# A change to a kernel

A Trainium2 kernel in raw Bass. Each change is traced through the code before it is run; then its result is given, and at the end why.

## The inputs

From the reference program:

~~~python
D_MODEL = 1024
BATCH = 1
SEQ = 256
DEPTH = 2
D_MIX = D_MODEL
CONV_W = D_MIX // 4
CONV_K = 31
POOL_W = D_MIX // 4
POOL_WINDOWS = (2, 4, 8, 16)
POOL_G = 4
POOL_GW = POOL_W // POOL_G
HEAD_DIM = 64
ATTN_W = D_MIX // 2
N_HEADS = ATTN_W // HEAD_DIM
IDX_HEADS = 4
IDX_DIM = 64
TOPK_MAX = 256
Q_BLOCK = 128
ROPE_THETA = 10000.0
PLE_DIM = 256
EPS = 1e-6
SPLITS = (CONV_W, CONV_W, CONV_W,
          POOL_W, POOL_W,
          ATTN_W, ATTN_W, ATTN_W, ATTN_W,
          IDX_HEADS * IDX_DIM, IDX_DIM, IDX_HEADS)
D_IN = 3 * CONV_W + 2 * POOL_W + 4 * ATTN_W + IDX_HEADS * IDX_DIM + IDX_DIM + IDX_HEADS
CTX_LEN = 256
GRID_W = 64
NEG_INF = -1e30
GLA_HEADS = 6
GLA_DK = 32
GLA_DV = 64
GLA_LOWRANK = 16
GLA_TAU = 16.0
GLA_CHUNK = 16
ROPE_BASE = 10000.0
SC_WIDTH = 256
SC_GROUPS = 4
NA_HEADS = 6
NA_DH = 64
NA_WIN_ROWS = 8
NA_WIN_COLS = 16
FFN_DIM = 2816
GLA_QK = GLA_HEADS * GLA_DK
GLA_V = GLA_HEADS * GLA_DV
NA_W = NA_HEADS * NA_DH
_drawn_inputs = setup_inputs
def setup_inputs(seed=0):
    out = dict(first_inputs(seed))
    for name, value in second_inputs(seed + 1).items():
        if name != "x":
            out[name + "_2"] = value
    return out
def setup_inputs(seed=0):
    import zlib
    import numpy as np
    out = dict(_drawn_inputs(seed))
    spreads = {}
    factors = {'conv_dw_b': 4.73,
     'conv_ln_b': 8.0,
     'conv_pw_b': 5.814,
     'pool_b': 6.271,
     'gla_wg2_fw_2': 2.916,
     'gla_bg_fw_2': 8.0,
     'gla_wg2_bw_2': 2.872,
     'gla_bg_bw_2': 8.0,
     'gla_norm_g_2': 6.386,
     'sc_conv_b_2': 8.0,
     'na_rpb_2': 64.0,
     'ffn_conv_b_2': 7.119,
     'norm_ffn_g_2': 2.962}
    for name, (base, spread) in spreads.items():
        noise = np.random.default_rng([zlib.crc32(name.encode()), seed]).standard_normal(out[name].shape)
        drawn = base * np.exp(spread * noise) if base else spread * noise
        out[name] = __import__('jax').numpy.asarray(drawn.astype(out[name].dtype))
    for name, factor in factors.items():
        out[name] = (out[name] * factor).astype(out[name].dtype)
    return out
~~~

## The kernel

This version passes the check below. Parts that the changes do not touch are left out, as marked.

~~~python
from contextlib import ExitStack
import numpy as np
import concourse.bass as bass
from concourse import mybir
F32 = mybir.dt.float32
F32R = mybir.dt.float32r
ALU = mybir.AluOpType
ACT = mybir.ActivationFunctionType
AX_X = mybir.AxisListType.X
P = 128
T = 256
TC = 512
TT = T // P
NTOK = TC // P
D = 1024
KS = D // P
DEPTH = 2
UNIT = 1024
EPS = 1e-6
# ... lines 20 to 36 left out
CTX_SUMS_AT = 6
# ... lines 38 to 49 left out
FT = FFN // P
# ... lines 51 to 91 left out
def stream():
    widths, native, beside = [], [], []
    def add(ws, unsplit=False):
# ... lines 95 to 135 left out
def layout(names):
    out, at = {}, 0
    for name, n in names:
# ... lines 139 to 145 stand in the diff
def build(nc, ws, prm, crep, cc, c1, c2, xt, ptin, mat1, wgp, nab, out):
    with ExitStack() as ctx:
        sems = {}
        def S(name):
            if name not in sems:
                sems[name] = ctx.enter_context(nc.semaphore(name))
            return sems[name]
        def sb(stack, name, shape, dt=F32):
            return stack.enter_context(nc.sbuf_tensor(name, shape, dt))
        X = sb(ctx, "X", [P, KS, TC])
# ... lines 156 to 159 left out
        WLO = sb(ctx, "WLO", [P, SPL, UNIT], F32R)
        CST = sb(ctx, "CST", [P, NCC])
        PRM = sb(ctx, "PRM", [P, NPC])
        MOD = sb(ctx, "MOD", [P, DEPTH, 48, 2])
        GM = sb(ctx, "GM", [P, KS, 2])
# ... lines 165 to 170 stand in the diff
            return CST[:, a:a + n]
# ... lines 172 to 201 left out
        MS1 = sb(st, "MS1", [P, 4, T])
# ... lines 203 to 220 left out
        GS = sb(mix, "GS", [P, 4, 24])
# ... lines 222 to 245 left out
        TB2 = sb(st, "TB2", [P, KS, TC])
# ... lines 247 to 255 left out
        bank = [ctx.enter_context(nc.psum_tensor(f"bank{i}", [P, 512], F32)) for i in range(8)]
# ... lines 257 to 310 left out
            def nth(self, name, k=1):
                self.seen[name] = self.seen.get(name, 0) + k
                return self.seen[name]
# ... lines 314 to 321 left out
        def ends_pair(it, uc=False):
# ... lines 323 to 352 left out
        def _(pool):
# ... lines 354 to 377 left out
            for l in range(DEPTH):
# ... lines 379 to 383 left out
                nt = 4 if l < DEPTH - 1 else 2
# ... lines 385 to 416 left out
        def _(pe):
# ... lines 418 to 446 left out
                                           cst("sel")[:, 0:2 * tiles], start=True, stop=True)
# ... lines 448 to 527 left out
            def first_values():
# ... lines 529 to 547 left out
                units = {}
# ... lines 549 to 564 left out
            def half_sums(c, sq):
                b, last = 4 + c, sq.shape[1] - 1
                if b in held:
                    pe.wait_ge(*held[b])
                if c == 0:
# ... lines 570 to 576 stand in the diff
                                               start=(k == 0 and t == 0), stop=(k == last and t == TT - 1))
                ins.then_inc(S("ms_ready"), 1)
                read_by(b, "ms_eps")
            def half_spread(c):
                b = 4 + c
                pe.wait_ge(S("r_tok"), me.nth("r_tok"))
# ... lines 583 to 586 left out
                ins.then_inc(S("r_spread"), 1)
                if c == 1:
                    held[4] = held[5] = (S("t_ready"), me.nth("t_ready", 2 * KS))
            def last_tile_by_halves(slabs, rhs, sq, spread_at):
                units, b0 = [], me.next_tile()
# ... lines 592 to 614 left out
            def pair_by_halves():
# ... lines 616 to 621 left out
                for i, (s, c) in enumerate(HALF_ORDER):
# ... lines 623 to 626 left out
                    given = ("l_split", "x_split")[c]
# ... lines 628 to 638 left out
            def values_by_halves():
                def part(u, c, done, between=None):
                    hi, lo = units[u]
                    given = ("l_split", "x_split")[c]
# ... lines 643 to 660 left out
                units = {}
# ... lines 662 to 681 left out
            def stats_behind(m, n, sq):
                if m < KS - 1:
                    return
# ... lines 685 to 696 stand in the diff
                ins.then_inc(S("ms_ready"), 1)
                read_by(4, "ms_eps")
            def attention(items, score, p, pt_bank, out, uc=False, between=None):
# ... lines 700 to 722 left out
                                ins = nc.tensor.transpose(bank[b][:, c0 + k * P:c0 + (k + 1) * P], p[:, j % 3, e, k * P:(k + 1) * P], cst("ident"))
# ... lines 724 to 761 left out
            def spread_scales(given, done, n=TT):
                pe.wait_ge(S(given), me.nth(given))
                pe.wait_ge(*held[4])
                for t in range(n):
                    ins = nc.tensor.transpose(bank[4][:, t * P:(t + 1) * P], GR[:, 3, t:t + 1].broadcast_to([P, P]), cst("ident"))
                ins.then_inc(S(done), 1)
# ... lines 768 to 883 left out
                        ins = nc.tensor.matmul(bank[b][:, 0:T], cst("ones256"), src[:, k, :], start=(k == 0), stop=(k == 1))
# ... lines 885 to 965 left out
            for l in range(DEPTH):
                uc = l < DEPTH - 1
                n, rhs = (TC, x_all) if uc else (T, x_lat)
                seqs = 2 if uc else 1
# ... lines 970 to 1031 left out
                            ins = nc.tensor.transpose(bank[b][:, k * P:(k + 1) * P], KX[:, j, k * P:(k + 1) * P], cst("ident"))
# ... lines 1033 to 1119 left out
                            ins = nc.tensor.matmul(bank[4][:, 6 * i + 2 * k:6 * i + 2 * k + 2], OM[:, k, i * P:(i + 1) * P], cst("blk2"),
                                                   start=True, stop=True)
# ... lines 1122 to 1210 left out
                for m in range(KS):
# ... lines 1212 to 1219 stand in the diff
                for m in range(KS - 1 if uc else KS):
                    fm(FT, n, lambda s: (HHI[:, s, 0:n], HLO[:, s, 0:n]), "wo_freed", "hid_split" if m == 0 else None)
                if uc:
# ... lines 1223 to 1227 left out
        def _(act):
            me = Side(act, "act")
            split = 0
            def A(out, in_, func=ACT.Copy, **kw):
                return nc.scalar.activation(out, in_, func, **kw)
# ... lines 1233 to 1243 left out
            def rest(n=1):
                for _ in range(n):
                    me.u += 1
                    split_to(me.u + AHEAD)
# ... lines 1248 to 1255 left out
            def shift_hi(l, n, shift, rests=()):
                for s in range(KS):
                    if s in rests:
                        rest()
                    for c in range(n // T):
                        w = slice(c * T, (c + 1) * T)
                        act.wait_ge(S("t_ready"), me.nth("t_ready"))
                        A(NHI[:, s, w], TB2[:, s, w], ACT.Identity, bias=MOD[:, l, shift + s, c:c + 1]).then_inc(S("xh_ready"), 1)
            def copy_rows(b, tiles=1):
# ... lines 1265 to 1267 left out
                    act.wait_ge(S("cols_ready"), me.nth("cols_ready"))
# ... lines 1269 to 1282 stand in the diff
                    if i == sq_at:
                        act.wait_ge(S("wo_freed"), me.nth("wo_freed"))
                        A(sq[:, sq.shape[1] - 1, T:TC], X[:, KS - 1, T:TC], ACT.Square).then_inc(S("sq_ready"), 1)
                    if i in rests:
                        rest()
# ... lines 1288 to 1294 stand in the diff
            def residual(n, units, sq, halves=False):
                ring = sq.shape[1]
                for m in range(KS + 2):
                    if halves and m == KS + 1:
# ... lines 1299 to 1311 stand in the diff
                            act.wait_ge(S("sq_used"), 2 * summed[0] + (m - 4) // 2)
                        k = min(KS, ring) - 2 + m - KS
                        A(sq[:, k, 0:n], X[:, m - 2, 0:n], ACT.Square).then_inc(S("sq_ready"), 1)
                summed[0] += 1
                me.tile += KS
            def unscaled_hi(l, s):
                A(NHI[:, s, 0:T], X[:, s, 0:T], ACT.Identity, scale=prm_col(f"norm{l}", s)).then_inc(S("xh_ready"), 1)
            def split_hi(n, src, o, given, slabs=range(KS), first=0):
                for s in slabs:
                    act.wait_ge(S(given), me.nth(given))
# ... lines 1322 to 1351 left out
            for l in range(DEPTH):
                if l == 0:
                    for k in range(KS // 2):
                        act.wait_ge(S(f"ld_x{k}"), 16)
                        for s in (2 * k, 2 * k + 1):
                            unscaled_hi(l, s)
# ... lines 1358 to 1364 stand in the diff
                for s in range(KS):
                    if s in (2, 5, 7):
                        rest()
# ... lines 1368 to 1371 left out
                    if s == 0:
                        act.wait_ge(S("r_spread"), l + 1)
                        A(MS1[:, 3, :], bank[4][:, 0:T]).then_inc(S("r_copied"), 1)
                    act.wait_ge(S("t_ready"), me.nth("t_ready"))
                    A(NHI[:, s, T:TC], Y1[:, s, :]).then_inc(S("xh_ready"), 1)
                act.wait_ge(S("r_tok"), me.nth("r_tok"))
                for t in range(TT):
                    made_values(t, TT)
                    A(V1[:, t, :], bank[6 + t][:], ACT.Identity, scale=GR[:, 3, t:t + 1]).then_inc(S("v_freed"), 1)
# ... lines 1381 to 1399 left out
                def beside(t):
                    if t == 2:
                        for qt in range(TT):
                            act.wait_ge(S("wi_ready"), me.nth("wi_ready"))
                            A(WI[:, qt, :], bank[6 + qt][:, 64:64 + IDXH]).then_inc(S("wi_freed"), 1)
                    if l > 0 and t == 0:
                        act.wait_ge(S("ld_ctx"), 16)
                    if l > 0 and 1 <= t <= 4:
                        A(PL[:, 2 * t - 2:2 * t, :], X[:, 2 * t - 2:2 * t, T:TC], ACT.Square).then_inc(S("csq_ready"), 1)
# ... lines 1409 to 1418 left out
                for t in range(UNDIVIDED):
# ... lines 1420 to 1422 left out
                    A(Z[:, t, :], Z[:, t, :], ACT.Identity, bias=prm_col(f"bin{l}", t)).then_inc(S("z_freed"), 1)
                    beside(t)
                for t in range(UNDIVIDED, NZ1):
# ... lines 1426 to 1430 left out
                    A(Z[:, t, :], bank[t % 4 if t < ATTEND_FROM - 1 else t % 2][:, 0:T], ACT.Identity,
                      bias=prm_col(f"bin{l}", t)).then_inc(S("z_freed"), 1)
# ... lines 1433 to 1435 left out
                    if t == ROW_GROUP_AT - 1:
# ... lines 1437 to 1443 stand in the diff
# ... lines 1444 to 1477 left out
                    if t == 23:
                        act.wait_ge(S("pv_done"), 8 * l + 8)
                        out(1)
# ... lines 1481 to 1487 stand in the diff
# ... lines 1488 to 1491 left out
                rest()
# ... lines 1493 to 1504 left out
                for m in range(2):
                    act.wait_ge(S("pw_ready"), me.nth("pw_ready"))
                    A(CT[:, m, :], bank[6 + m][:, 0:T], ACT.Identity, bias=prm_col(f"pwb{l}", m)).then_inc(S("pw_freed"), 1)
                split_hi(T, CT, 0, "y_ready", range(2))
                for m in range(KS):
                    rest()
                    if m >= 1:
                        act.wait_ge(S("wo_freed"), me.nth("wo_freed"))
                        A(ZH[:, m - 1, :], X[:, m - 1, 0:T]).then_inc(S("xh_ready"), 1)
                act.wait_ge(S("wo_freed"), me.nth("wo_freed"))
                A(ZH[:, KS - 1, :], X[:, KS - 1, 0:T]).then_inc(S("xh_ready"), 1)
                me.tile += KS
                for m in range(KS + 2):
# ... lines 1518 to 1527 left out
                    if l > 0 and m < KS:
# ... lines 1529 to 1535 stand in the diff
            me.seen["z_freed"] = NZ1 * DEPTH
            for l in range(DEPTH):
                uc = l < DEPTH - 1
                n = TC if uc else T
                seqs = 2 if uc else 1
# ... lines 1541 to 1658 left out
                for k in range(3):
                    act.wait_ge(S("gpv_done"), me.nth("gpv_done"))
# ... lines 1661 to 1667 stand in the diff
                            A(NHI[:, 3 + k, 0:n], ZB[:, Z2["scx"] + k, 0:n]).then_inc(S("xh_ready"), 1)
# ... lines 1669 to 1679 left out
                softmax(items2(uc), L2, PT2, ST2, 1.0, done2, False, end_of_gated)
# ... lines 1681 to 1687 stand in the diff
                    if p < FT:
                        for w in range(2):
# ... lines 1690 to 1693 left out
                            A(CF[:, w, p % 3, 0:n], bank[me.next_tile()][:, 0:n], ACT.Identity,
                              bias=prm_col(f"fb{l}", j), scale=prm_col(f"fw{l}", 2 * FT + j)).then_inc(S("centre_ready"), 1)
# ... lines 1696 to 1701 left out
                    if p >= 2:
                        act.wait_ge(S("hid_ready"), me.nth("hid_ready"))
# ... lines 1704 to 1710 stand in the diff
            V = nc.vector
# ... lines 1712 to 1722 left out
            def rest(n=1):
                for _ in range(n):
                    me.u += 1
                    split_to(me.u + AHEAD)
# ... lines 1727 to 1743 stand in the diff
                at = min(2 * (m - 5), sq.shape[1] - 2)
                dve.wait_ge(S("sq_ready"), me.nth("sq_ready", 2 if m == KS - 2 else 1))
                if m == KS - 1:
                    dve.wait_ge(S("sq_used"), me.nth("sq_used"))
# ... lines 1748 to 1763 stand in the diff
                V.tensor_tensor(Y1[:, 0:2, :], Y1[:, 0:2, :], Y1[:, 2 * k:2 * k + 2, :], ALU.add).then_inc(S("sq_sum"), 1)
                dve.wait_ge(S("sq_sum"), me.nth("sq_sum"))
            def divide(l, t):
                dve.wait_ge(S("unit_done"), (4 + NZ1 + 2 + 2 * KS) * l + 4 + t + 1)
                V.tensor_tensor(Z[:, t, :], bank[t][:, 0:T], MS1[:, 3, :], ALU.mult).then_inc(S("zr_ready"), 1)
# ... lines 1769 to 1772 left out
            def split_lo(n, src, o, done, slabs=range(KS)):
                for s in slabs:
                    dve.wait_ge(S("xh_ready"), me.nth("xh_ready"))
                    V.tensor_tensor(NLO[:, s, o:o + n], src[:, s, 0:n], NHI[:, s, o:o + n].bitcast(F32), ALU.subtract).then_inc(S(done), 1)
# ... lines 1777 to 1833 left out
            for l in range(DEPTH):
                if l == 0:
                    dve.wait_ge(S("ld_gain"), 16)
                    for k in range(KS // 2):
                        for s in (2 * k, 2 * k + 1):
                            unscaled_lo(l, s)
                        split_to((1, 1, 2, 2)[k])
# ... lines 1841 to 1849 stand in the diff
                    if s in (2, 5, 7):
                        rest()
                    if s == 0:
                        dve.wait_ge(S("r_copied"), l + 1)
                    if s < KS:
                        V.scalar_tensor_tensor(Y1[:, s, :], X[:, s, 0:T], prm_col(f"norm{l}", s), MS1[:, 3, :],
                                               ALU.mult, ALU.mult).then_inc(S("t_ready"), 1)
# ... lines 1857 to 1897 left out
                        V.tensor_tensor(sc, sc, causal, ALU.add).then_inc(S("dve_chain"), 1)
# ... lines 1899 to 1905 left out
                        V.tensor_scalar(MB[:, qt, 0:nk], sc, -2.0e38, -1.0e30, ALU.is_gt, ALU.mult).then_inc(S("dve_chain"), 1)
                        dve.wait_ge(S("dve_chain"), me.nth("dve_chain"))
                        V.tensor_tensor(MB[:, qt, 0:nk], MB[:, qt, 0:nk], causal, ALU.add).then_inc(S("dve_chain"), 1)
# ... lines 1909 to 1951 left out
                for t in range(NZ1):
                    if t == NZ1 - 1:
                        dve.wait_ge(S("cstat_ready"), me.nth("cstat_ready"))
                        V.tensor_tensor(CV[:], CV[:], bc(bank[4][:, 0:T], 2), ALU.subtract).then_inc(S("xc_ready"), 1)
# ... lines 1956 to 1962 left out
                    if t not in (0, NZ1 - 2):
                        rest()
                    if t == ROW_GROUP_AT + 1:
                        modulation(5, 2)
                    if l > 0 and t == CTX_SUMS_AT - 1:
                        dve.wait_ge(S("csq_ready"), KS // 2)
# ... lines 1969 to 1979 stand in the diff
# ... lines 1980 to 2010 left out
                me.seen["z_freed"] = zb + NZ1
                def lows(src, slabs, first):
                    for m in slabs:
                        dve.wait_ge(S("xh_ready"), me.nth("xh_ready"))
# ... lines 2015 to 2023 stand in the diff
# ... lines 2024 to 2031 left out
                if l > 0:
# ... lines 2033 to 2035 left out
                    V.tensor_tensor(GF[:], GM[:, :, 0], prm_col("fin1", 0, KS), ALU.mult).then_inc(S("gf_made"), 1)
                    dve.wait_ge(S("rc_copied"), 1)
                me.tile += KS
                for m in range(KS):
# ... lines 2040 to 2043 left out
                    V.tensor_tensor(X[:, m, 0:T], X[:, m, 0:T], bank[me.next_tile()][:, 0:T], ALU.add).then_inc(S("wo_freed"), 1)
# ... lines 2045 to 2053 left out
                for m in range(KS):
                    rest()
                    dve.wait_ge(S("gate_freed"), me.nth("gate_freed"))
                    V.tensor_tensor(PL[:, m, :], PL[:, m, :], SG[:, m % 2, :], ALU.mult).then_inc(S("dve_chain"), 1)
                    dve.wait_ge(S("dve_chain"), me.nth("dve_chain"))
                    V.tensor_tensor(X[:, m, 0:T], X[:, m, 0:T], PL[:, m, :], ALU.add).then_inc(S("x_new"), 1)
# ... lines 2060 to 2070 left out
                    unscaled_lo(1, KS - 1)
# ... lines 2072 to 2083 stand in the diff
            for s in range(KS + 1):
                if s == 6:
                    rest()
                if s < KS:
                    V.scalar_tensor_tensor(TB2[:, s, 0:T], X[:, s, 0:T], GF[:, s:s + 1], bank[4][:, 0:T],
                                           ALU.mult, ALU.mult).then_inc(S("t_ready"), 1)
                if s >= 1:
                    dve.wait_ge(S("xh_ready"), me.nth("xh_ready"))
                    dve.wait_ge(S("t_ready"), me.nth("t_ready"))
# ... lines 2093 to 2097 left out
            def modulate(l, n, gain, shift, scale, rests=()):
                seqs = n // T
                V.scalar_tensor_tensor(GM[:, :, 0:seqs], MOD[:, l, scale:scale + KS, 0:seqs], 1.0, bl(prm_col(gain, 0, KS), seqs),
                                       ALU.add, ALU.mult).then_inc(S("dve_chain"), 1)
                dve.wait_ge(S("dve_chain"), me.nth("dve_chain"))
# ... lines 2103 to 2109 stand in the diff
                    dve.wait_ge(S("xh_ready"), me.nth("xh_ready"))
                    dve.wait_ge(S("t_ready"), me.nth("t_ready"))
                    return V.scalar_tensor_tensor(NLO[:, s, w], TB2[:, s, w], MOD[:, l, shift + s, c:c + 1],
                                                  NHI[:, s, w].bitcast(F32), ALU.add, ALU.subtract)
                for s in range(KS + 1):
                    if s in rests:
                        rest()
                    if s < KS:
                        scaled(s, 0)
                    if s >= 1:
                        for c in range(seqs):
# ... lines 2121 to 2126 stand in the diff
                V.scalar_tensor_tensor(X[:, KS - 1, T:TC], bank[6][:, 0:T], MOD[:, l, gate + KS - 1, 1:2], X[:, KS - 1, T:TC],
                                       ALU.mult, ALU.add).then_inc(S("wo_freed"), 1)
            tile_end = [0]
            def modulate_by_halves(l, gain, shift, scale, before, beside_hidden, residual_at, root_at, rests, split_at=None):
                V.scalar_tensor_tensor(GM[:], MOD[:, l, scale:scale + KS, :], 1.0, bl(prm_col(gain, 0, KS), 2),
                                       ALU.add, ALU.mult).then_inc(S("dve_chain"), 1)
                dve.wait_ge(S("dve_chain"), me.nth("dve_chain"))
# ... lines 2134 to 2142 stand in the diff
                                           bank[4 + c][:, 0:T], ALU.mult, ALU.mult).then_inc(S("t_ready"), 1)
                def low(i):
# ... lines 2145 to 2147 left out
                    dve.wait_ge(S("t_ready"), me.nth("t_ready"))
# ... lines 2149 to 2160 left out
                dve.wait_ge(S("r_spread"), me.nth("r_spread"))
                for i in range(2 * KS + 1):
# ... lines 2163 to 2172 left out
                    if i == KS - 2:
                        low(i - 1)
                        dve.wait_ge(S("r_spread"), me.nth("r_spread"))
# ... lines 2176 to 2180 left out
                    if i >= 1:
# ... lines 2182 to 2190 stand in the diff
                                               ALU.mult, ALU.add).then_inc(S("wo_lat"), 1)
                        continue
# ... lines 2193 to 2199 stand in the diff
                        w = slice(c * T, (c + 1) * T)
                        ins = V.scalar_tensor_tensor(X[:, m, w], b[:, w], MOD[:, l, gate + m, c:c + 1], X[:, m, w],
# ... lines 2202 to 2206 left out
            for l in range(DEPTH):
                uc = l < DEPTH - 1
                n = TC if uc else T
                seqs = 2 if uc else 1
                nt = 2 * seqs
# ... lines 2212 to 2227 left out
                    V.tensor_tensor(a, a, x, ALU.mult).then_inc(S("dve_chain"), 1)
                    dve.wait_ge(S("dve_chain"), me.nth("dve_chain"))
                    w = [prm_col(f"scw{l}", 2 * tap + k) for tap in range(3)]
                    V.tensor_scalar(x, a, w[1], prm_col(f"scbias{l}", k), ALU.mult, ALU.add).then_inc(S("dve_chain"), 1)
                    dve.wait_ge(S("dve_chain"), me.nth("dve_chain"))
                    a, y = seq(a, n), seq(x, n)
                    V.scalar_tensor_tensor(y[:, :, 1:], a[:, :, :-1], w[0], y[:, :, 1:], ALU.mult, ALU.add).then_inc(S("dve_chain"), 1)
                    dve.wait_ge(S("dve_chain"), me.nth("dve_chain"))
                    V.scalar_tensor_tensor(y[:, :, :-1], a[:, :, 1:], w[2], y[:, :, :-1], ALU.mult, ALU.add).then_inc(S("dve_chain"), 1)
# ... lines 2237 to 2298 left out
                def keep_own_heads():
# ... lines 2300 to 2310 left out
                    V.tensor_tensor(SZ[:, 1536:1920].rearrange("p (q v) -> p q v", v=P)[:, kinds, :],
                                    bank[6][:, 0:384].rearrange("p (q v) -> p q v", v=P)[:, kinds, :],
                                    bc(c2v("bd2"), 1 + seqs), ALU.mult).then_inc(S("sz_ready"), 1)
                def masks(i):
# ... lines 2315 to 2325 left out
                    last = across(bank[4][:], 4)
                    V.tensor_tensor(across(two, 2), last[:, :, 0:2, :], mask("maskf", 2), ALU.mult)
                    V.tensor_tensor(across(OM[:, 2, 0:T], 2), last[:, :, 2:4, :], mask("maskb", 2), ALU.mult).then_inc(S("am_read"), 1)
# ... lines 2329 to 2332 left out
                def output(k):
                    z = ZB[:, Z2["r"] + k, 0:n]
# ... lines 2335 to 2343 stand in the diff
                    V.tensor_tensor(z, z, bank[O_BANK[k]][:, 0:n], ALU.mult).then_inc(S("yo_ready"), 1)
# ... lines 2345 to 2397 left out
                for i in range(nt):
                    masks(i)
# ... lines 2400 to 2409 stand in the diff
                    if i == 3:
# ... lines 2411 to 2514 left out
def constants():
    f = np.float32
    cc, c1, c2 = np.zeros((P, NCC), f), np.zeros((P, NC1), f), np.zeros((P, NC2), f)
    def put(arr, table, name, value):
        a, n = table[name]
        arr[:, a:a + n] = value
# ... lines 2521 to 2554 left out
    put(c2, C2, "uf", np.concatenate([tri, np.full((P, P), 1 / 16.0)], 1))
    put(c2, C2, "ub", np.concatenate([np.full((P, P), 1 / 16.0), tri.T], 1))
    put(c2, C2, "maskf", i[:, None] <= i[None, :])
    put(c2, C2, "maskb", i[:, None] >= i[None, :])
    v = np.arange(T)
# ... lines 2560 to 2565 stand in the diff
    t = np.arange(T)
# ... lines 2567 to 2572 left out
def kernel(**inp):
# ... lines 2574 to 2579 left out
    def put(units):
        nonlocal at
        for u in units:
            assert u.shape[1] == WIDTHS[at]
            ws[W_AT[at], :, 0:u.shape[1]] = u
            at += 1
# ... lines 2586 to 2659 left out
    cc, c1, c2 = constants()
# ... lines 2661 to 2668 left out
~~~

## The check

Each version is built for the chip and then run in the instruction-level simulator with its race detector on. The run must end, and the outputs must be finite and agree with the reference within bounds. A version can fail by a data race, a semaphore race, a deadlock, NaN or inf, wrong values, a read of memory that it has not written, or a refusal by the build. The simulator fills memory that was never written with NaN and refuses most reads of bytes that still belong to an earlier tile. The race detector takes semaphore waits and drains, with what follows from them, as order. Queue order serves between TensorE's matmuls and transposes, except in the row-tile case below; on another engine it does not order a compute instruction's write after an earlier compute instruction's read, whatever the distance. It also counts as data races, when nothing orders them, two engines on one PSUM bank and 32-partition quadrant, reads included; two matmuls from different row tiles of one tiling mode into one bank and quadrant; and two Pool instructions in which different Q7 cores both read or both write the same 16 partitions, the cores being counted from each operand's start partition. A wait on an engine's compute instruction covers its earlier compute instructions. Most reads of SBUF or PSUM bytes last written under another tensor's name are refused, padding included.

## Change 1, to the kernel above

~~~diff
--- before.py
+++ after.py
@@ -139,7 +139,7 @@
         out[name] = (at, n)
         at += n
     return out, at
-CC, NCC = layout([("ident", P), ("ones", P), ("ones256", P), ("blk", P), ("glrone", 1), ("sel", 10), ("qsc", 1), ("blk2", 2)])
+CC, NCC = layout([("ident", P), ("ones", P), ("ones256", P), ("blk", P), ("glrone", 1), ("sel", 10), ("qsc", 1), ("blk2", 2), ("eps", 1)])
 C1, NC1 = layout([("perm", P), ("cos", T), ("sin", T), ("causal", 2 * T), ("win0", 4 * T), ("win1", 4 * P)])
 C2, NC2 = layout([("perm", P), ("cos", T), ("sin", T), ("uf", T), ("ub", T), ("maskf", P), ("maskb", P),
                   ("bd4", T), ("bd2", P)])
@@ -165,6 +165,7 @@
         CV2 = sb(ctx, "CV2", [P, KS, 40])
         ROWS = sb(ctx, "ROWS", [P, 512])
         GR = sb(ctx, "GR", [P, 4, 2 * TT])
+        UNREAD = sb(ctx, "UNREAD", [P, 1])
         PICK = sb(ctx, "PICK", [P, 2 * NTOK - 1])
         def cst(name):
             a, n = CC[name]
@@ -570,7 +571,7 @@
                     pe.wait_ge(S("sq_gathered"), me.nth("sq_gathered"))
                     me.nth("sq_ready", KS // 2)
                 pe.wait_ge(S("sq_ready"), me.nth("sq_ready"))
-                for k in (0, last):
+                for k in (0, last - 1, last):
                     for t in range(TT):
                         ins = nc.tensor.matmul(bank[b][:, 0:TT], sq[:, k, c * T + t * P:c * T + (t + 1) * P],
                                                PICK[:, NTOK - 1 - t:NTOK - 1 - t + TT],
@@ -685,12 +686,11 @@
                 if 4 in held:
                     pe.wait_ge(*held[4])
                 nt, last = n // P, sq.shape[1] - 1
-                for k in (0, last):
+                for k in (0, last - 1, last):
                     if k == 0:
                         pe.wait_ge(S("sq_gathered"), me.nth("sq_gathered"))
                     else:
-                        me.nth("sq_ready", KS // 2)
-                        pe.wait_ge(S("sq_ready"), me.nth("sq_ready"))
+                        pe.wait_ge(S("sq_ready"), me.nth("sq_ready", 1 if k == last else KS // 2))
                     for t in range(nt):
                         ins = nc.tensor.matmul(bank[4][:, 0:nt], sq[:, k, t * P:(t + 1) * P], PICK[:, NTOK - 1 - t:NTOK - 1 - t + nt],
                                                start=(k == 0 and t == 0), stop=(k == last and t == nt - 1))
@@ -1212,8 +1212,13 @@
                     if m > 0:
                         fm(KS, n, rhs, "wo_freed")
                     stats_behind(m, n, SQ2)
-                spread_scales("r_tok", "r_spread", n // P)
-                held[4] = (S("t_ready"), me.nth("t_ready", KS * seqs))
+                spread_scales("r_tok", "r_spread")
+                if uc:
+                    pe.wait_ge(*held[5])
+                    for t in range(TT):
+                        ins = nc.tensor.transpose(bank[5][:, t * P:(t + 1) * P], GR[:, 3, TT + t:TT + t + 1].broadcast_to([P, P]), cst("ident"))
+                    ins.then_inc(S("r_spread"), 1)
+                held[4] = held[5] = (S("t_ready"), me.nth("t_ready", KS * seqs))
                 fm_side_by_side(AHEAD, n, rhs, "up_freed", "x_split")
                 for m in range(AHEAD, 2 * FT):
                     fm(KS, n, rhs, "up_freed")
@@ -1269,14 +1274,16 @@
                 made_rows[0] += 1
                 A(ROWS[:], bank[b][:]).then_inc(S("rows_copied"), 1)
             made_rows = [0]
-            def guess(m, g, given):
+            def guess(m, g, given, bias=0.0):
                 act.wait_ge(S(given), me.nth(given))
-                A(g, m, ACT.Abs_reciprocal_sqrt).then_inc(S("rs_guess"), 1)
+                A(g, m, ACT.Abs_reciprocal_sqrt, bias=bias).then_inc(S("rs_guess"), 1)
+            def load_root_table():
+                A(UNREAD[:], cst("eps"), ACT.Abs_reciprocal_sqrt)
             def squares(n, sq, s, k):
                 A(sq[:, k:k + 2, 0:n], X[:, s:s + 2, 0:n], ACT.Square).then_inc(S("sq_ready"), 1)
             summed = [0]
             def shift_by_halves(l, shift, beside_hidden, sq, sq_at, root_at, rests, split_at=None):
-                guess(GR[:, 0, 0:TT], GR[:, 2, 0:TT], "ms_eps")
+                guess(bank[4][:, 0:TT], GR[:, 2, 0:TT], "ms_ready", cst("eps"))
                 if -1 in rests:
                     rest()
                 for i, (s, c) in enumerate(HALF_ORDER):
@@ -1288,7 +1295,7 @@
                     if i == split_at:
                         split_to(me.u + 1 + AHEAD)
                     if i == root_at:
-                        guess(GR[:, 0, TT:], GR[:, 2, TT:], "ms_eps")
+                        guess(bank[5][:, 0:TT], GR[:, 2, TT:], "ms_ready", cst("eps"))
                     act.wait_ge(S("t_ready"), me.nth("t_ready"))
                     A(NHI[:, s, c * T:(c + 1) * T], scaled_half(s, c, beside_hidden), ACT.Identity,
                       bias=MOD[:, l, shift + s, c:c + 1]).then_inc(S("xh_ready"), 1)
@@ -1299,13 +1306,15 @@
                         act.wait_ge(S("wo_lat"), me.nth("wo_lat"))
                         A(sq[:, ring - 1, 0:T], X[:, KS - 1, 0:T], ACT.Square).then_inc(S("sq_ready"), 1)
                         continue
-                    if m < KS:
-                        rest(1 if halves and m == KS - 1 else units)
                     if m >= 3 and m % 2 == 1 and m < KS:
                         act.wait_ge(S("wo_freed"), me.nth("wo_freed", 2))
                         if m - 3 >= ring:
                             act.wait_ge(S("sq_used"), 2 * summed[0] + (m - 5) // 2)
                         squares(n, sq, m - 3, min(m - 3, ring - 2))
+                    if m < KS:
+                        rest(1 if halves and m == KS - 1 else units)
+                    if m == KS:
+                        load_root_table()
                     if m >= KS:
                         act.wait_ge(S("wo_freed"), me.nth("wo_freed"))
                         if m == KS and m - 2 >= ring:
@@ -1358,7 +1367,9 @@
                         squares(T, Y1, 2 * k, 2 * k)
                         split_to((1, 1, 2, 2)[k])
                 rest(2 if l == 0 else 1)
-                guess(GR[:, 0, 0:TT], GR[:, 2, 0:TT], "ms_eps")
+                if l == 0:
+                    act.wait_ge(S("ld_cst"), 16)
+                guess(bank[4][:, 0:TT], GR[:, 2, 0:TT], "ms_ready", cst("eps"))
                 if l > 0:
                     rest()
                 zb = NZ1 * l
@@ -1437,7 +1448,7 @@
                         copy_rows(5, 2)
                     beside(t)
                     if l > 0 and t == CTX_SUMS_AT + 1:
-                        guess(GR[:, 0, 0:TT], GR[:, 2, 0:TT], "csum_eps")
+                        guess(bank[4][:, 0:TT], GR[:, 2, 0:TT], "csum_ready", cst("eps"))
                     if t == 3:
                         act.wait_ge(S("ki_roped"), l + 1)
                         A(Z[64:P, Z1["kiwi"], :], Z[0:64, Z1["kiwi"], :]).then_inc(S("ki_ready"), 1)
@@ -1481,7 +1492,8 @@
                         silu("cgate", 0, 2)
                 me.seen["pv_done"] = 8 * (l + 1)
                 silu("pgate", 2, 2)
-                guess(MS1[:, 0, :], MS1[:, 2, :], "cvar_eps")
+                act.wait_ge(S("cstat_ready"), me.nth("cstat_ready"))
+                guess(bank[5][:, 0:T], MS1[:, 2, :], "cstat_ready", cst("eps"))
                 def ple(u, tiles):
                     for j in tiles:
                         if j < 3:
@@ -1529,7 +1541,10 @@
                         act.wait_ge(S("tc_ready"), m + 1)
                         A(NHI[:, m, T:TC], TBC[:, m, :], ACT.Identity, bias=MOD[:, 0, SH1 + m, 1:2]).then_inc(S("xh_ready"), 1)
             rest()
+            load_root_table()
+            me.seen["ms_eps"] = DEPTH
             guess(GR[:, 0, :], GR[:, 2, :], "ms_eps")
+            me.nth("ms_ready")
             act.wait_ge(S("x_split"), me.nth("x_split", KS * DEPTH))
             act.wait_ge(S("y_split"), me.nth("y_split", KS * DEPTH))
             act.wait_ge(S("pw_freed"), 2 * DEPTH)
@@ -1661,7 +1676,7 @@
                     A(OM[:, k, 0:n], bank[O_BANK[k]][:, 0:n], ACT.Square).then_inc(S("osq_ready"), 1)
                 def end_of_gated(i):
                     if i == 0:
-                        guess(GS[:, 0, 0:12 * seqs], GS[:, 2, 0:12 * seqs], "oms_eps")
+                        guess(bank[4][:, 0:12 * seqs], GS[:, 2, 0:12 * seqs], "oms_ready", cst("eps"))
                     if i == 1:
                         act.wait_ge(S("sc_ready"), me.nth("sc_ready", 2))
                         for k in range(2):
@@ -1681,7 +1696,7 @@
                 act.wait_ge(S("y_split"), me.nth("y_split", KS))
                 me.from_bank_3()
                 residual(n, 1, SQ2)
-                guess(GR[:, 0, 0:n // P], GR[:, 2, 0:n // P], "ms_eps")
+                guess(bank[4][:, 0:n // P], GR[:, 2, 0:n // P], "ms_ready", cst("eps"))
                 shift_hi(l, n, SH2)
                 act.wait_ge(S("x_split"), me.nth("x_split", KS))
                 for p in range(FT + 2):
@@ -1704,7 +1719,7 @@
                         A(HHI[:, p - 2, 0:n], CF[:, 1, (p - 2) % 3, 0:n]).then_inc(S("hh_ready"), 1)
                 act.wait_ge(S("hid_split"), me.nth("hid_split", 3))
                 residual(n, 3, SQF, uc)
-            guess(GR[:, 0, 0:TT], GR[:, 2, 0:TT], "ms_eps")
+            guess(bank[4][:, 0:TT], GR[:, 2, 0:TT], "ms_ready", cst("eps"))
         @block.vector
         def _(dve):
             me = Side(dve, "dve")
@@ -1727,17 +1742,18 @@
             def unit(n=1):
                 rest(n)
                 dve.wait_ge(S("unit_done"), me.u)
-            def rsqrt(m, g, t, out, done="dve_chain", beside=None):
+            def rsqrt(m, eps, read, g, t, out, done="dve_chain", beside=None):
                 dve.wait_ge(S("rs_guess"), me.nth("rs_guess"))
-                for o, last in ((g, "dve_chain"), (out, done)):
-                    V.scalar_tensor_tensor(t, m, -0.5, g, ALU.mult, ALU.mult).then_inc(S("dve_chain"), 1)
-                    if beside is not None:
-                        beside(o is out)
-                    dve.wait_ge(S("dve_chain"), me.nth("dve_chain"))
-                    V.tensor_tensor(t, t, g, ALU.mult).then_inc(S("dve_chain"), 1)
-                    dve.wait_ge(S("dve_chain"), me.nth("dve_chain"))
-                    V.scalar_tensor_tensor(o, t, 1.5, g, ALU.add, ALU.mult).then_inc(S(last), 1)
-                    dve.wait_ge(S(last), me.nth(last))
+                V.scalar_tensor_tensor(t, m, eps, g, ALU.add, ALU.mult).then_inc(S(read), 1)
+                if beside is not None:
+                    beside(0)
+                dve.wait_ge(S(read), me.nth(read))
+                V.scalar_tensor_tensor(t, t, -0.5, g, ALU.mult, ALU.mult).then_inc(S("dve_chain"), 1)
+                if beside is not None:
+                    beside(1)
+                dve.wait_ge(S("dve_chain"), me.nth("dve_chain"))
+                V.scalar_tensor_tensor(out, t, 1.5, g, ALU.add, ALU.mult).then_inc(S(done), 1)
+                dve.wait_ge(S(done), me.nth(done))
             def add_squares(m, n, sq):
                 if m < KS - 2:
                     return
@@ -1748,16 +1764,11 @@
                 V.tensor_tensor(sq[:, 0:2, 0:n], sq[:, 0:2, 0:n], sq[:, at:at + 2, 0:n], ALU.add).then_inc(S("sq_used"), 1)
                 if m == KS - 1:
                     dve.wait_ge(S("sq_used"), me.nth("sq_used"))
-                    V.tensor_tensor(sq[:, 0, 0:n], sq[:, 0, 0:n], sq[:, 1, 0:n], ALU.add).then_inc(S("dve_chain"), 1)
-                    dve.wait_ge(S("dve_chain"), me.nth("dve_chain"))
-                    dve.wait_ge(S("sq_ready"), me.nth("sq_ready"))
-                    V.tensor_tensor(sq[:, 0, 0:n], sq[:, 0, 0:n], sq[:, sq.shape[1] - 2, 0:n], ALU.add).then_inc(S("sq_gathered"), 1)
-                    me.nth("sq_ready")
+                    V.tensor_tensor(sq[:, 0, 0:n], sq[:, 0, 0:n], sq[:, 1, 0:n], ALU.add).then_inc(S("sq_gathered"), 1)
+                    me.nth("sq_ready", 2)
             def stats(n):
                 nt = n // P
-                dve.wait_ge(S("ms_ready"), me.nth("ms_ready"))
-                V.tensor_scalar(GR[:, 0, 0:nt], bank[4][:, 0:nt], EPS, None, ALU.add).then_inc(S("ms_eps"), 1)
-                rsqrt(*(GR[:, i, 0:nt] for i in (0, 2, 1, 3)), "r_tok")
+                rsqrt(bank[4][:, 0:nt], EPS, "ms_eps", *(GR[:, i, 0:nt] for i in (2, 1, 3)), "r_tok")
                 dve.wait_ge(S("r_spread"), me.nth("r_spread"))
             def gather_squares(k):
                 dve.wait_ge(S("sq_ready"), me.nth("sq_ready", 2 if k == 1 else 1))
@@ -1841,9 +1852,7 @@
                         if k > 0:
                             gather_squares(k)
                 rest(2 if l == 0 else 1)
-                dve.wait_ge(S("ms_ready"), me.nth("ms_ready"))
-                V.tensor_scalar(GR[:, 0, 0:TT], bank[4][:, 0:TT], EPS, None, ALU.add).then_inc(S("ms_eps"), 1)
-                rsqrt(*(GR[:, i, 0:TT] for i in (0, 2, 1, 3)), "r_tok")
+                rsqrt(bank[4][:, 0:TT], EPS, "ms_eps", *(GR[:, i, 0:TT] for i in (2, 1, 3)), "r_tok")
                 if l > 0:
                     rest()
                 for s in range(KS + 1):
@@ -1969,11 +1978,8 @@
                         for n in (4, 2):
                             V.tensor_tensor(PL[:, 0:n, :], PL[:, 0:n, :], PL[:, n:2 * n, :], ALU.add).then_inc(S("csq_sum"), 1)
                             dve.wait_ge(S("csq_sum"), me.nth("csq_sum"))
-                    if l > 0 and t == CTX_SUMS_AT + 1:
-                        dve.wait_ge(S("csum_ready"), 1)
-                        V.tensor_scalar(GR[:, 0, 0:TT], bank[4][:, 0:TT], EPS, None, ALU.add).then_inc(S("csum_eps"), 1)
                     if l > 0 and t == CTX_SUMS_AT + 2:
-                        rsqrt(*(GR[:, i, 0:TT] for i in (0, 2, 1, 3)), "rc_tok")
+                        rsqrt(bank[4][:, 0:TT], EPS, "csum_eps", *(GR[:, i, 0:TT] for i in (2, 1, 3)), "rc_tok")
                     if t == 7:
                         dve.wait_ge(S("glu_ready"), l + 1)
                         dve.wait_ge(S("z_freed"), zb + Z1["val"] + 2)
@@ -2015,9 +2021,7 @@
                         V.tensor_tensor(NLO[:, first + m, 0:T], src[:, m, :], NHI[:, first + m, 0:T].bitcast(F32),
                                         ALU.subtract).then_inc(S("y_split"), 1)
                 split_to(me.u + 1 + AHEAD)
-                dve.wait_ge(S("cstat_ready"), me.nth("cstat_ready"))
-                V.tensor_scalar(MS1[:, 0, :], bank[5][:, 0:T], EPS, None, ALU.add).then_inc(S("cvar_eps"), 1)
-                rsqrt(MS1[:, 0, :], MS1[:, 2, :], MS1[:, 1, :], MS1[:, 3, :])
+                rsqrt(bank[5][:, 0:T], EPS, "cvar_eps", MS1[:, 2, :], MS1[:, 1, :], MS1[:, 3, :])
                 V.tensor_tensor(CV[:], CV[:], bc(MS1[:, 3, :], 2), ALU.mult).then_inc(S("cn_ready"), 1)
                 rest(2)
                 lows(OB, range(4), 4)
@@ -2072,12 +2076,13 @@
                 else:
                     me.nth("sq_ready", KS // 2)
             rest()
-            dve.wait_ge(S("ms_ready"), me.nth("ms_ready"))
+            dve.wait_ge(S("ms_ready"), DEPTH + 1)
             sums = bank[4][:, 0:2 * TT].rearrange("p (t k) -> p t k", k=2)
             V.tensor_scalar(GR[:, 0, TT:], sums[:, :, 0], EPS, None, ALU.add).then_inc(S("dve_chain"), 1)
             dve.wait_ge(S("dve_chain"), me.nth("dve_chain"))
             V.scalar_tensor_tensor(GR[:, 0, 0:TT], GR[:, 0, TT:], EPS, sums[:, :, 1], ALU.mult, ALU.add).then_inc(S("ms_eps"), 1)
-            rsqrt(*(GR[:, i, :] for i in (0, 2, 1, 3)), "r_tok")
+            rsqrt(GR[:, 0, :], 0.0, "dve_chain", *(GR[:, i, :] for i in (2, 1, 3)), "r_tok")
+            me.nth("ms_eps")
             me.seen["r_spread"] = DEPTH + 1
             dve.wait_ge(S("r_spread"), DEPTH + 1)
             me.seen["t_ready"] = KS * DEPTH
@@ -2103,7 +2108,7 @@
                 stats(n)
                 def scaled(s, c):
                     w = slice(c * T, (c + 1) * T)
-                    V.scalar_tensor_tensor(TB2[:, s, w], X[:, s, w], GM[:, s, c:c + 1], bank[4][:, w],
+                    V.scalar_tensor_tensor(TB2[:, s, w], X[:, s, w], GM[:, s, c:c + 1], bank[4 + c][:, 0:T],
                                            ALU.mult, ALU.mult).then_inc(S("t_ready"), 1)
                 def low(s, c):
                     w = slice(c * T, (c + 1) * T)
@@ -2121,6 +2126,8 @@
                             ins = low(s - 1, c)
                         ins.then_inc(S("x_split"), 1)
                     if s < KS and seqs == 2:
+                        if s == 0:
+                            dve.wait_ge(S("r_spread"), me.nth("r_spread"))
                         scaled(s, 1)
             def last_residual(l, gate):
                 dve.wait_ge(S("unit_done"), tile_end[0])
@@ -2134,9 +2141,7 @@
                 me.nth("sq_ready")
                 def root(c, beside=None):
                     g = slice(TT * c, TT * (c + 1))
-                    dve.wait_ge(S("ms_ready"), me.nth("ms_ready"))
-                    V.tensor_scalar(GR[:, 0, g], bank[4 + c][:, 0:TT], EPS, None, ALU.add).then_inc(S("ms_eps"), 1)
-                    rsqrt(*(GR[:, i, g] for i in (0, 2, 1, 3)), "r_tok", beside)
+                    rsqrt(bank[4 + c][:, 0:TT], EPS, "ms_eps", *(GR[:, i, g] for i in (2, 1, 3)), "r_tok", beside)
                 def scaled(i):
                     s, c = HALF_ORDER[i]
                     V.scalar_tensor_tensor(scaled_half(s, c, beside_hidden), X[:, s, c * T:(c + 1) * T], GM[:, s, c:c + 1],
@@ -2182,9 +2187,9 @@
                         low(i - 1)
             def residual(l, n, gate, units, sq, dots=(), halves=False):
                 for m in range(KS):
+                    add_squares(m, n, sq)
                     if halves and m == KS - 1:
                         rest()
-                        add_squares(m, n, sq)
                         tile_end[0] = me.u + units - 1
                         dve.wait_ge(S("lat_made"), me.nth("lat_made"))
                         V.scalar_tensor_tensor(X[:, m, 0:T], bank[me.next_tile()][:, 0:T], MOD[:, l, gate + m, 0:1], X[:, m, 0:T],
@@ -2193,7 +2198,6 @@
                     rest(units)
                     for _ in range(dots[m] if dots else 0):
                         dot()
-                    add_squares(m, n, sq)
                     dve.wait_ge(S("unit_done"), me.u)
                     b = bank[me.next_tile()]
                     for c in range(n // T):
@@ -2335,9 +2339,6 @@
                     dve.wait_ge(S("osq_ready"), me.nth("osq_ready"))
                     V.scalar_tensor_tensor(z, bank[O_BANK[k]][:, 0:n], prm_col(f"glag{l}"), z,
                                            ALU.mult, ALU.mult).then_inc(S("og_read"), 1)
-                def output_eps():
-                    dve.wait_ge(S("oms_ready"), me.nth("oms_ready"))
-                    V.tensor_scalar(GS[:, 0, 0:6 * nt], bank[4][:, 0:6 * nt], EPS, None, ALU.add).then_inc(S("oms_eps"), 1)
                 def output_norm(k):
                     z = ZB[:, Z2["r"] + k, 0:n]
                     dve.wait_ge(S("osc_ready"), me.nth("osc_ready"))
@@ -2400,10 +2401,8 @@
                 for k in range(3):
                     output(k)
                 def end_of_gated(i):
-                    if i == 0:
-                        output_eps()
                     if i == 1:
-                        rsqrt(*(GS[:, j, 0:6 * nt] for j in (0, 2, 1, 3)), "ors_ready")
+                        rsqrt(bank[4][:, 0:6 * nt], EPS, "oms_eps", *(GS[:, j, 0:6 * nt] for j in (2, 1, 3)), "ors_ready")
                     if i == 2:
                         for k in range(3):
                             output_norm(k)
@@ -2560,6 +2559,7 @@
     put(c2, C2, "bd4", i[:, None] // GDK == v[None, :] // GDV)
     put(c2, C2, "bd2", i[:, None] // GDK % 2 == i[None, :] // GDV)
     put(cc, CC, "qsc", np.where(i < 64, GDK ** -0.5, 1.0)[:, None])
+    put(cc, CC, "eps", EPS)
     put(cc, CC, "blk2", (i[:, None] // GDV == np.arange(2)[None, :]) / float(GDV))
     return cc, c1, c2
 def bias_index():
~~~

### Trace

1. Hunks in order.
- `CC` gains `("eps", 1)`; `UNREAD` [P, 1] is new.
- PE `half_sums` and `stats_behind` add slot `last - 1` of `sq`; the `sq_ready` counts change.
- The uc spread now uses bank 5 for the context half, with a second `r_spread`; `held[5]` changes.
- ACT `guess` takes a bias and reads banks 4 or 5 behind `ms_ready`, `csum_ready`, `cstat_ready`, `oms_ready`. `load_root_table` is added, and squares move before `rest`. There is a new `ld_cst` wait, and `ms_eps`/`ms_ready` counts are set by hand.
- DVE `rsqrt` reads PSUM itself and makes one Newton step. `add_squares` is shortened and called before the rest, `output_eps` is removed, and `scaled` reads `bank[4 + c]`.
- `constants` puts EPS.

2. Does the new `rsqrt` compute the same thing? t = (m + eps)·g, then t = -0.5·t·g, then out = (t + 1.5)·g. That is one Newton step on a guess of 1/sqrt(m + eps), and ACT forms m + eps through the bias. The final norm passes eps 0.0 with eps already in `GR[:, 0]`, and ACT uses bias 0.0 there, which is consistent. One step fewer squares the guess's relative error once; the Trainium skill gives no error for this function. Even an error of 1e-4 would fall to about 1e-8, so this closes unless the table is crude. Each `scalar_tensor_tensor` has at most one PSUM tensor (m), inside the one-PSUM-input rule of the Trainium skill's PSUM page.

3. Can ACT and DVE touch bank 4 together? ACT reads after `ms_ready`; DVE starts with `wait_ge(S("rs_guess"), ...)` before its read of m. PE's next write waits for `ms_eps`, which the DVE read raises, and that read follows ACT's. One wait therefore covers both readers. The same chain serves `csum_eps`, `cvar_eps` and `oms_eps`, whose PE waits are in lines left out.

4. Counts of `ms_eps` and `ms_ready`. First program: DVE raises `ms_eps` to 1, 2, and the final `V.scalar_tensor_tensor(... "ms_eps")` makes 3. ACT sets `seen = DEPTH`, so its guess waits for 3. ACT counted `ms_ready` 1 and 2, and `me.nth("ms_ready")` makes 3. DVE no longer counts `ms_ready` and waits for `DEPTH + 1` = 3. DVE's own `me.nth("ms_eps")` brings it to 3, so the next rsqrt waits for 4. Second program: the SH2 norm takes one `ms_ready`, the halves take two, the l = 1 norm one, the final one, and ACT guesses equally often. These agree.

5. `cstat_ready` for ACT: is it off by one? DVE consumes one for the mean (bank 4) and one for the variance (bank 5) per layer. ACT waits `nth` (2l + 1) and then the guess waits `nth` (2l + 2). DVE's explicit variance wait is gone, but `rs_guess` follows ACT's. `csum_ready` gives 1, as DVE used before. Closed.

6. Squares ring, n = 512, KS = 8. ACT: m = 3 slots 0,1 (`sq_ready` 1); m = 5 slots 2,3 (2); m = 7 slots `min(4, ring-2)` (3); m = 8 slot ring-2, slab 6 (4); m = 9 slot ring-1, slab 7 (5). DVE: m = 6 waits for 2 and adds slots 2,3; m = 7 waits for 3 and adds slabs 4,5; then slot 0 += slot 1, `sq_gathered`. Slabs 0..5 sit in slot 0, slab 6 in `last - 1`, slab 7 in `last`. PE sums (0, last-1, last), so every slab counts once. PE in `stats_behind` waits for 4 and then 5. `half_sums` at c = 0 adds KS//2 and one more, so it waits for 5, and c = 1 for 6. DVE counts 3 + 2 = 5, plus the one in `modulate_by_halves` = 6. All agree.

7. Could slot ring-2 be overwritten while DVE adds slabs 4,5? When 6 >= ring, ACT at m = 8 waits `sq_used` at 2·summed + 2, the m = 7 addition. The later write of slot ring-1 follows that wait. The next residual's writes come after ACT's guess, which waited `ms_ready`, so PE's new read of `last - 1` is past. Closed.

8. Deadlock from moving squares before `rest` and `add_squares` before `rest(units)`? ACT m = 3 waits for two `wo_freed`: tiles 0,1, whose splits were made before or in the rests at m = 0..2. ACT m = 5 needs tiles 0..3, splits made through m = 4. ACT m = 7 needs tiles 0..5 and, for a ring up to 4, `sq_used` +1 from DVE's m = 6. DVE m = 6 waits `sq_ready` 2, which needs only tiles 0..3; DVE has finished 0..5. DVE m = 7 waits for 3, which needs tiles 0..5; DVE has finished 0..6. DVE's rest at m = 3 may need ACT's split at m = 3, which stands behind tiles 0,1, already done. No cycle appears.

9. Spread over two banks. `spread_scales` writes bank 4 columns 0..255 after `r_tok`. Then `pe.wait_ge(*held[5])` and two transposes of `GR[:, 3, 2]` and `GR[:, 3, 3]` go into bank 5. `GR` has 4 columns and `stats(512)` writes all of them. Is bank 5 free of earlier readers? `r_tok` is DVE's instruction after all its earlier ones and after `rs_guess`, so it covers ACT and DVE. The key in `held[5]` must exist from earlier; a `read_by` for bank 5 (`cvar_eps`) would be in omitted lines. DVE takes the first `r_spread` in `stats` and the second before `scaled(0, 1)`. For l = 1, seqs = 1 and there is one. `t_ready` order stays s,0 then s,1, as `shift_hi` expects. DVE reads bank 4 while PE writes bank 5, with no shared bank.

10. Bank release moved later: the `csum_eps` read goes from t = 7 to t = 8, `oms_eps` from item 0 to item 1. Would PE need bank 4 before DVE gets there? PE's scale spreads wait for `rc_tok` and `ors_ready`, which were produced at those same later places. A different PE use of bank 4 in between would be in omitted lines; none is printed.

11. Write after read on guesses. `GR[:, 2]` is rewritten only after `ms_ready`, whose PE sums follow DVE's `r_tok`. Halves use disjoint columns. For csum, ACT already waited `r_tok`. `MS1[:, 2, :]` is written after the second `cstat_ready`, which follows DVE's `xc_ready`; no printed DVE read of it lies after that except this rsqrt, which waits `rs_guess`. `GS[:, 2]` follows the last layer's `ors_ready`. `GR[:, 0]` is now written only at the final norm, and rsqrt reads it after `rs_guess`, itself behind `ms_eps`.

12. `UNREAD`: ACT writes it repeatedly with no increment. Between two calls ACT raises `xh_ready`, DVE waits it and raises `x_split`, and ACT waits that; a wait covers earlier instructions, so the writes are ordered. `cst("eps")` is written by the constants load, which ACT awaits with `ld_cst` 16 before the first guess; the load's issue is omitted. The put fills it with EPS, [P, 1], a legal per-partition bias.

13. `beside` inside `rsqrt`: formerly False then True, now 0 then 1, each between an instruction and its wait. The call follows the `ms_eps` increment, and PE can reuse the bank only after that read. Growth is 8 bytes per partition plus padding, small.

14. Weighing: no fault is met in the printed lines. The riskiest new access is PE's transposes into bank 5, closed by the `r_tok` wait in `spread_scales` and the second `r_spread` wait. What remains is omitted bank-4 holds and the accuracy of one Newton step. The forecast is that it passes.

Verdict before the run: it passes the check (chance of passing: 80 in 100).

### Result

The version failed with a data race.

~~~text
PsumBankConflict: PSUM bank conflict (core 0): DVE READ(bank4) and the earlier PE WRITE(bank4) both use PSUM bank 4, partitions 0-31, and nothing orders them: the earlier instruction is PE instruction #1592 and engine DVE is only synchronized with PE instructions through #1556.
Prior Instruction I-2954 :  PE Matmult out=[dt.float32@bank4_set:[[512, 128], [1, 256]]] in=[dt.float32@CV_set+256:[[512, 128], [1, 256]], dt.float32@CST_set+256:[[527, 128], [1, 128]]] start_tensor_calc=False stop_tensor_calc=True tile_size=(128, 128) tile_position=(0, 0)  update:S[cstat_ready]++1
Current Instruction I-13261 : DVE TensorTensor wait:S[cstat_ready]>=2 out=[dt.float32@CV_set:[[512, 128], [1, 512]]] in=[dt.float32@CV_set:[[512, 128], [1, 512]], dt.float32@bank4_set:[[512, 128], [0, 2], [1, 256]]] op=AluOpType.subtract  update:S[xc_ready]++1
~~~

## Trying a fix

DVE subtracts the mean held in bank 4 while waiting only for `cstat_ready` >= 2, but PE instruction #1592 is still writing that bank. PE raises `cstat_ready` twice per layer: mean in bank 4, variance in bank 5. The DVE formerly counted both. The change deleted its variance wait, `dve.wait_ge(S("cstat_ready"), me.nth("cstat_ready"))`, and the count with it. Layer 0's subtraction still waits for 1, but layer 1's waits for 2, which is layer 0's variance; its own mean is increment 3. The repair can keep one DVE count for each variance. No wait is needed there, because `rsqrt` follows ACT's guess, which waits for 2l + 2. The other DVE waits removed leave no stale count: `ms_ready` and `csum_ready` are explicit or gone, and `oms_ready` has no printed DVE user left.

~~~diff
--- before.py
+++ after.py
@@ -2023,4 +2023,5 @@
                 split_to(me.u + 1 + AHEAD)
                 rsqrt(bank[5][:, 0:T], EPS, "cvar_eps", MS1[:, 2, :], MS1[:, 1, :], MS1[:, 3, :])
+                me.nth("cstat_ready")
                 V.tensor_tensor(CV[:], CV[:], bc(MS1[:, 3, :], 2), ALU.mult).then_inc(S("cn_ready"), 1)
                 rest(2)
~~~

With the count kept, the DVE's mean waits are for 1 and 3, while ACT's remain 1, 2, 3 and 4. No new wait is issued for the variance, and layer 1's mean wait gets back the target of 3 that it had in the passing version before change 1, so a new cycle is unlikely, and no space is used. The first race ended the run in layer 1 of the first program, so a fault in the second program could still be hidden: the bank 5 spread, the later `oms_eps` read or the accuracy of one Newton step. The printed counts there agree, so passing is likely. Chance of passing: 82 in 100.

The patched version passed the check.

The run confirms that counting the variance on DVE removes the race and that the rest of change 1 passes the check with it; no chip ran the patched version. It cures the fault and gives up nothing of the change. No hunk was tested alone. The cause's "PE instruction #1592 is still writing that bank" says too much: the message reports that nothing orders read and write, not that they overlapped. The PE lines that raise `cstat_ready` are left out: the message shows the matmul into bank 4 raising it, and the two raises per layer are read from DVE's two old waits and ACT's two new ones.

## Why change 1 failed

The rule is the check's: two engines on one bank and 32-partition quadrant must be ordered. Before the change, DVE's own variance wait both ordered the variance read of bank 5 and advanced the running count for the next layer's mean. The wait for `rs_guess` replaced only the order on bank 5, so in layer 1 the mean read of bank 4 lost its order.

A chip is exposed too (not run): the read may take old bank contents as the mean, or overlap the matmul, which the Trainium skill's PSUM page says raises `PSUM_COLLISION` and mostly gives the reader wrong data.

The trace in hindsight. Step 5 went wrong. It said that DVE "consumes one for the mean (bank 4) and one for the variance (bank 5) per layer", then noted that "DVE's explicit variance wait is gone, but `rs_guess` follows ACT's", and closed. It recounted ACT's targets, 2l + 1 and 2l + 2, correctly, but did not recount DVE's and assumed that replacing the order was enough.

The mean wait under `if t == NZ1 - 1:` still uses `me.nth`, so following DVE's count through the second layer would have shown the loss.

Step 4 did this recount for `ms_ready`, where the surviving DVE wait became the literal `DEPTH + 1`. The same recount was owed to `cstat_ready`. Step 14's "no fault is met in the printed lines" carried the same error. It ranked the bank 5 spread as riskiest and placed the remaining doubt in bank-4 holds and Newton accuracy. The race was on bank 4, but it came from a printed count and not from an omitted hold, and the patched version passed with all three left as they were.

To carry over. When a change deletes a wait whose target comes from a running counter such as `me.nth`, recompute the targets of that engine's remaining waits on the same semaphore, later passes of the loop included, even where another wait supplies the deleted order.
